# A change to a kernel

A Trainium2 kernel in raw Bass. Each change is traced through the code before it is run; then its result is given, and at the end why.

## The inputs

From the reference program:

~~~python
D_MODEL = 1024
BATCH = 1
SEQ = 512
DEPTH = 4
N_MIXERS = 3
HEAD_DIM = 64
N_HEADS = D_MODEL // HEAD_DIM
Q_BLOCK = 128
NSA_KV_GROUPS = 4
NSA_CMP_LEN = 32
NSA_CMP_STRIDE = 16
NSA_CMP_HIDDEN = 256
NSA_SEL_LEN = 64
NSA_TOP_N = 16
NSA_WINDOW = 512
NSA_IN_DIM = N_HEADS * HEAD_DIM + 6 * NSA_KV_GROUPS * HEAD_DIM + 3 * N_HEADS
SB_IN_DIM = 3 * N_HEADS * HEAD_DIM
SWA_KV_HEADS = 2
SWA_WINDOW = 128
SWA_IN_DIM = (N_HEADS + 2 * SWA_KV_HEADS) * HEAD_DIM
D_FF = 2816
CONV_WIDTH = 3
RMS_EPS = 1e-6
NEG_INF = -1e30
SEL_FORCE = 1e4
N_NSA_LAYERS = (DEPTH + 2) // 3
N_SB_LAYERS = (DEPTH + 1) // 3
N_SWA_LAYERS = DEPTH // 3
kernel_name = "hybrid_nsa_stickbreak_swasink_convffn"
_drawn_inputs = setup_inputs
def setup_inputs(seed: int = 0) -> dict:
    key = jax.random.key(seed)
    ks = jax.random.split(key, 20)
    f32 = jnp.float32
    hd = N_HEADS * HEAD_DIM
    def nrm(k, shape, fan_in):
        return jax.random.normal(k, shape, f32) * fan_in ** -0.5
    return {
        'x': jax.random.normal(ks[0], (BATCH, SEQ, D_MODEL), f32),
        'norm_g': 1.0 + 0.1 * jax.random.normal(ks[1], (DEPTH, 4, D_MODEL), f32),
        'nsa_w_in': nrm(ks[2], (N_NSA_LAYERS, D_MODEL, NSA_IN_DIM), D_MODEL),
        'nsa_cmp_pos': 0.1 * jax.random.normal(ks[3], (N_NSA_LAYERS, 2, NSA_CMP_LEN, HEAD_DIM), f32),
        'nsa_cmp_w1': nrm(ks[4], (N_NSA_LAYERS, 2, NSA_CMP_LEN * HEAD_DIM, NSA_CMP_HIDDEN), NSA_CMP_LEN * HEAD_DIM),
        'nsa_cmp_w2': nrm(ks[5], (N_NSA_LAYERS, 2, NSA_CMP_HIDDEN, HEAD_DIM), NSA_CMP_HIDDEN),
        'nsa_w_out': nrm(ks[6], (N_NSA_LAYERS, hd, D_MODEL), hd),
        'sb_w_in': nrm(ks[7], (N_SB_LAYERS, D_MODEL, SB_IN_DIM), D_MODEL),
        'sb_w_out': nrm(ks[8], (N_SB_LAYERS, hd, D_MODEL), hd),
        'swa_w_in': nrm(ks[9], (N_SWA_LAYERS, D_MODEL, SWA_IN_DIM), D_MODEL),
        'swa_sinks': 0.5 * jax.random.normal(ks[10], (N_SWA_LAYERS, N_HEADS), f32),
        'swa_w_out': nrm(ks[11], (N_SWA_LAYERS, hd, D_MODEL), hd),
        'ffn_w_up': nrm(ks[12], (DEPTH, D_MODEL, 2 * D_FF), D_MODEL),
        'ffn_conv_w': nrm(ks[13], (DEPTH, CONV_WIDTH, 2 * D_FF), CONV_WIDTH),
        'ffn_conv_b': 0.02 * jax.random.normal(ks[14], (DEPTH, 2 * D_FF), f32),
        'ffn_w_down': nrm(ks[15], (DEPTH, D_FF, D_MODEL), D_FF),
    }
def setup_inputs(seed=0):
    import zlib
    import numpy as np
    out = dict(_drawn_inputs(seed))
    spreads = {}
    factors = {}
    for name, (base, spread) in spreads.items():
        noise = np.random.default_rng([zlib.crc32(name.encode()), seed]).standard_normal(out[name].shape)
        drawn = base * np.exp(spread * noise) if base else spread * noise
        out[name] = jnp.asarray(drawn.astype(out[name].dtype))
    for name, factor in factors.items():
        out[name] = (out[name] * factor).astype(out[name].dtype)
    return out
~~~

## The kernel

This version passes the check below. Parts that the changes do not touch are left out, as marked.

~~~python
from contextlib import ExitStack
import numpy as np
import concourse.bass as bass
from concourse import mybir
F32 = mybir.dt.float32
F32R = mybir.dt.float32r
ALU = mybir.AluOpType
ACT = mybir.ActivationFunctionType
AX_X = mybir.AxisListType.X
P = 128
D = 1024
T = 512
DC = D // P
TC = T // P
TH = T // 2
DEPTH = 4
# ... lines 17 to 19 left out
R = H // G
SG = 2
DFF = 2816
FC = DFF // P
# ... lines 24 to 31 left out
AHEAD = 3
UP_PANELS = FC // 2
UP_UNITS = 4 * UP_PANELS
DOWN_UNITS = FC
# ... lines 36 to 43 left out
class Marks:
    def __init__(self, sem, start=0):
        self.sem, self.n, self.off, self.first = sem, start, None, start
    def then(self, ins):
        ins.then_inc(self.sem, 1)
        self.n += 1
        return self.n if self.off is None else self.off + self.n
# ... lines 51 to 56 left out
def at(i, step, n):
    return n if i is None else i * step + n
class Plan:
    def __init__(self, kinds):
        self.kinds = kinds
        self.mix_u, self.out_u, self.up_u, self.down_u = [], [], [], []
        self.mix_p, self.out_p, self.up_p, self.down_p = [], [], [], []
        u = p = 0
        for kind in kinds:
# ... lines 66 to 69 left out
            self.up_u.append(u)
            self.down_u.append(u + UP_UNITS)
            u += UP_UNITS + DOWN_UNITS
            self.mix_p.append(p)
            self.out_p.append(p + MIX_PANELS[kind] if kind else p)
# ... lines 75 to 77 left out
            self.down_p.append(p + UP_PANELS)
            p += UP_PANELS + 2
        self.units = u
def hybrid_layers(nc, ins, out, kinds=KIND):
    plan = Plan(kinds)
    base0 = (nc.sbuf_base + 63) // 64 * 64
    with ExitStack() as ctx:
        def sem(name):
            return ctx.enter_context(nc.semaphore(name))
# ... lines 87 to 100 left out
        xh = fixed("xh", [P, DC, T], F32R)
        xl = fixed("xl", [P, DC, T], F32R)
# ... lines 103 to 106 left out
        ones = small("ones", [P, P], F32)
        norm_g = small("norm_g", [P, DEPTH * 4, DC], F32)
        conv_w = small("conv_w", [P, 3, 2 * FC], F32)
        conv_b = small("conv_b", [P, 2 * FC], F32)
        eps = small("eps", [P, 1], F32)
        gg = small("gg", [P, 2 * DEPTH - 1], F32)
        rt = small("rt", [P, TC], F32)
        rb = small("rb", [P, T], F32)
        t_start = small.at
        ffn_t = Space(t_start, t_start + 16 * K + 256)
        ident = Space(t_start + 16 * K + 256, small.end)("ident", [P, P], F32)
        xo = ffn_t("xo", [P, 4, T + 2], F32)
        cv = ffn_t("cv", [P, 4, T], F32)
        norm_t = Space(t_start, small.end)
        sq = norm_t("sq", [P, 4, T], F32)
        ss = norm_t("ss", [P, T], F32)
        rn = norm_t("rn", [P, T], F32)
        dh = norm_t("dh", [P, 2, T], F32)
        arena = Space(A_, T_)
        ah = arena("ah", [P, FC, T], F32R)
        al = arena("al", [P, FC, T], F32R)
        mix_u = Space(A_, T_)("mix_u", [P, 4, T], F32)
        ffn_u = Space(24 * K, 32 * K)("ffn_u", [P, 4, T], F32)
        psum = ctx.enter_context(nc.psum_tensor("psum", [P, 8, 512], F32))
        consts_landed = sem("consts_landed")
        conv_landed = sem("conv_landed")
        x_landed = [sem(f"x_landed{k}") for k in range(DC // 2)]
        raw_landed = [sem(f"raw_landed{k}") for k in range(RING)]
        hi_done = sem("hi_done")
        split_done = sem("split_done")
        bank_done = sem("bank_done")
        qb_done = sem("qb_done")
        units_done = sem("units_done")
        evac_v = sem("evac_v")
        evac_s = sem("evac_s")
        ones_set = sem("ones_set")
        v_chain = sem("v_chain")
        s_chain = sem("s_chain")
        g_chain = sem("g_chain")
        sq_done = sem("sq_done")
        ss_done = sem("ss_done")
        ssum_done = sem("ssum_done")
        r_done = sem("r_done")
        sqa_done = sem("sqa_done")
        ssq_done = sem("ssq_done")
        hg_done = sem("hg_done")
        x0_done = sem("x0_done")
        xa_done = sem("xa_done")
# ... lines 155 to 160 stand in the diff
        ssh_done = sem("ssh_done")
        rsum_done = sem("rsum_done")
        rsum_read = sem("rsum_read")
        rb_done = sem("rb_done")
        zeros_set = sem("zeros_set")
        xo_done = sem("xo_done")
        tap_done = sem("tap_done")
        conv_done = sem("conv_done")
        silu_done = sem("silu_done")
        prod_done = sem("prod_done")
        ah_done = sem("ah_done")
        a_ready = sem("a_ready")
        out_landed = sem("out_landed")
        v_after, s_after = [0], [0]
        for kind in kinds:
            for reads in (MIX_READS[kind] + [(1, 0)] * 2 if kind else []) + [(1, 0)] * UP_PANELS + [(1, 0)] * 2:
                v_after.append(v_after[-1] + reads[0])
                s_after.append(s_after[-1] + reads[1])
        def panel_free(pe, p, i=None, step=0):
            if p >= 2:
                pe.wait_ge(evac_v, at(i, step, v_after[p - 1]))
                if s_after[p - 1]:
                    pe.wait_ge(evac_s, s_after[p - 1])
        def bank(p, o):
            return psum[:, 4 * (p % 2) + o, :]
        def load_unit(sp, src, u, i=None):
            if u >= RING or i is not None:
                sp.wait_ge(split_done, at(i, 4, u - RING + 1))
            sp.dma_start(w_raw[:, u % RING, :], src).then_inc(raw_landed[u % RING], 16)
        def load_units(sp, w, first, u0, count, done=0):
            head = min(count, RING)
            for k in range(done, head):
                load_unit(sp, w[first + k], u0 + k)
            turns = (count - head) // RING
            if turns:
                with sp.Fori(0, turns) as i:
                    for k in range(RING):
                        load_unit(sp, w[RING * i + (first + head + k)], u0 + head + k, i)
            for k in range(head + RING * turns, count):
                load_unit(sp, w[first + k], u0 + k)
        def split_hi(act, u, i=None):
            if u >= plan.units:
                return
            act.wait_ge(raw_landed[u % RING], at(i, 16, 16 * (u // RING + 1)))
            if u >= RING or i is not None:
                act.wait_ge(units_done, at(i, 4, u - RING + 1))
            nc.scalar.activation(w_hi[:, u % RING, :], w_raw[:, u % RING, :], ACT.Copy).then_inc(hi_done, 1)
        def split_lo(dve, u, i=None):
# ... lines 209 to 213 left out
        def split_his(act, u, count):
            count = min(count, plan.units - AHEAD - u)
            turns = count // 4 if count >= 8 else 0
            if turns:
                with act.Fori(0, turns) as i:
                    for k in range(4):
                        split_hi(act, u + k + AHEAD, i)
            for k in range(4 * turns, count):
                split_hi(act, u + k + AHEAD)
        def split_los(dve, u, count):
            count = min(count, plan.units - AHEAD - u)
            turns = count // 4 if count >= 8 else 0
            if turns:
                with dve.Fori(0, turns) as i:
                    for k in range(4):
                        split_lo(dve, u + k + AHEAD, i)
            for k in range(4 * turns, count):
                split_lo(dve, u + k + AHEAD)
# ... lines 232 to 245 left out
        def first_panel(pe, p, u0, n):
            panel_free(pe, p)
            for j in range(4):
# ... lines 249 to 251 left out
                for k in range(2):
                    c = 2 * j + k
                    parts = [(0, T)] if c or n == 0 else [(0, TH), (TH, T)]
                    for lo, hi in parts:
                        if hi < T:
                            pe.wait_ge(xa_done, n)
                        else:
                            pe.wait_ge(xh_done, 8 * n + c + 1)
                        pe.wait_ge(split_done, u + 1)
                        for o in range(4):
                            if o == 3 and hi < T:
                                pe.wait_ge(r_done, 2 * n)
                            nc.tensor.matmul(bank(p, o)[:, lo:hi], wh[:, k, o, :], xh[:, c, lo:hi], start=(c == 0 and lo == 0), stop=False,
                                             skip_group_check=True)
                            nc.tensor.matmul(bank(p, o)[:, lo:hi], wl[:, k, o, :], xh[:, c, lo:hi], start=False, stop=False,
                                             skip_group_check=True)
                    pe.wait_ge(x_ready, 8 * n + c + 1)
                    for o in range(4):
                        mm = nc.tensor.matmul(bank(p, o), wh[:, k, o, :], xl[:, c, :], start=False, stop=(c == DC - 1),
                                              skip_group_check=True)
                mm.then_inc(units_done, 1)
        def after_rsum(pe, p, u0, n, by_token):
# ... lines 274 to 277 left out
            for j in range(4):
                pe.wait_ge(split_done, u0 + j + 1)
                unit_matmuls(p, u0 + j, lambda k: xh[:, 2 * j + k, :], lambda k: xl[:, 2 * j + k, :], j == 0, j == 3) if j else first_by_bank(p, u0, sums_taken)
        def first_by_bank(p, u, before):
            wh = w_hi[:, u % RING, :].rearrange("p (k o c) -> p k o c", k=2, c=P)
            wl = w_lo[:, u % RING, :].rearrange("p (k o c) -> p k o c", k=2, c=P)
            for o in range(4):
                before(o)
                for k in range(2):
                    nc.tensor.matmul(bank(p, o), wh[:, k, o, :], xh[:, k, :], start=(k == 0), stop=False)
                    nc.tensor.matmul(bank(p, o), wl[:, k, o, :], xh[:, k, :], start=False, stop=False)
                    mm = nc.tensor.matmul(bank(p, o), wh[:, k, o, :], xl[:, k, :], start=False, stop=False)
            mm.then_inc(units_done, 1)
        def x_panel(pe, p, u0, n, i=None, step=0, turn=4, ready=None, banks=None, before=None):
            panel_free(pe, p, i, step)
            for j in range(4):
# ... lines 294 to 298 left out
                unit_matmuls(p, pe_u, lambda k: xh[:, 2 * j + k, :], lambda k: xl[:, 2 * j + k, :], j == 0, j == 3,
# ... lines 300 to 309 left out
        def act_rb(act, ch, n, p, by_token):
            act.wait_ge(rsum_done, n + 1)
            if by_token:
                act.wait_ge(s_chain, ch.then(nc.scalar.activation(rt[:], bank(p, 2)[:, 0:TC], ACT.Ln, bias=eps[:])))
                nc.scalar.activation(rt[:], rt[:], ACT.Exp, scale=-0.5)
# ... lines 315 to 317 left out
            nc.scalar.activation(rb[:], rb[:], ACT.Exp, scale=-0.5).then_inc(rb_done, 1)
        def pe_post(pe, s, p):
            panel_free(pe, p + 1)
            for a in range(2):
                half = slice(TH * a, TH * a + TH)
                pe.wait_ge(ssq_done, 3 * (s + 1))
                nc.tensor.matmul(mean_half(p, a), ones[:], ss[:, half], start=True, stop=False)
                if a == 0:
                    pe.wait_ge(sqa_done, s + 1)
                else:
                    pe.wait_ge(sq_done, 8 * (s + 1))
                nc.tensor.matmul(mean_half(p, a), ones[:], sq[:, 3, half], start=False, stop=True).then_inc(ssum_done, 1)
        def mean_half(p, a):
            return bank(p + 1, 2 + a)[:, 0:TH]
        def act_squares(act, s, half, p, u_end):
            if half:
                act.wait_ge(ss_done, s + 1)
                if s < 2 * len(kinds) - 1:
                    nc.scalar.activation(dh[:, 1, :], h[:, 0, :], ACT.Copy, scale=norm_g[:, 2 * s + 2, 0:1]).then_inc(hg_done, 1)
            for o in range(4):
                if o < 3:
                    act.wait_ge(bank_done, 6 * s + 3 * half + o + 1)
                else:
                    act.wait_ge(units_done, u_end)
                if half and o == 3:
                    nc.scalar.activation(sq[:, 3, 0:TH], bank(p, 3)[:, 0:TH], ACT.Square).then_inc(sqa_done, 1)
                    nc.scalar.activation(sq[:, 3, TH:T], bank(p, 3)[:, TH:T], ACT.Square).then_inc(sq_done, 1)
                else:
                    nc.scalar.activation(sq[:, o, :], bank(p, o), ACT.Square).then_inc(sq_done, 1)
        def dve_take_u(dve, s, p, u):
            for o in range(4):
                dve.wait_ge(sq_done, 8 * s + o + 1)
                nc.vector.tensor_copy(u[:, o, :], bank(p, o)).then_inc(u_done, 1)
            dve.wait_ge(u_done, 4 * (s + 1))
            dve.sem_inc(evac_v, 1)
        def dve_sum_squares(dve, s):
            dve.wait_ge(ss_done, s + 1)
            for o in range(3):
                dve.wait_ge(sq_done, 8 * s + 5 + o)
                dve.wait_ge(ssq_done, 3 * s + o)
                nc.vector.tensor_tensor(ss[:], ss[:], sq[:, o, :], ALU.add).then_inc(ssq_done, 1)
        def pool_sum_squares(pool, ch, s):
            pool.wait_ge(sq_done, 8 * s + 2)
            m = ch.then(nc.gpsimd.tensor_tensor(ss[:], sq[:, 0, :], sq[:, 1, :], ALU.add))
            pool.wait_ge(sq_done, 8 * s + 3)
            pool.wait_ge(g_chain, m)
            m = ch.then(nc.gpsimd.tensor_tensor(ss[:], ss[:], sq[:, 2, :], ALU.add))
            pool.wait_ge(sq_done, 8 * s + 4)
            pool.wait_ge(g_chain, m)
            nc.gpsimd.tensor_tensor(ss[:], ss[:], sq[:, 3, :], ALU.add).then_inc(ss_done, 1)
        def act_rn(act, ch, s, p):
            for a in range(2):
                half = slice(TH * a, TH * a + TH)
# ... lines 371 to 380 stand in the diff
                    dve.wait_ge(x_landed[c // 2], 16)
                    low(c)
                    if c % 2:
                        split_lo(dve, c // 2)
                return
            def update(c):
                if c < 4:
                    src, d = u[:, c, :], dh[:, c % 2, :]
# ... lines 389 to 395 stand in the diff
                    if c >= 2:
                        dve.wait_ge(h_done, 8 * s + c - 1)
                    update(c)
                dve.wait_ge(h_done, 8 * s + DC)
                dve.sem_inc(evac_v, 1)
                return
            for a in range(2):
                half = slice(TH * a, TH * a + TH)
                dve.wait_ge(r_done, 2 * s + a + 1)
                m = ch.then(nc.vector.scalar_tensor_tensor(dh[:, 0, half], u[:, 0, half], gg[:, s:s + 1], rn[:, half], ALU.mult, ALU.mult))
                dve.wait_ge(hg_done, s + 1)
                dve.wait_ge(v_chain, m)
                nc.vector.tensor_tensor(dh[:, 0, half], dh[:, 0, half], dh[:, 1, half], ALU.add).then_inc(x0_done, 1)
            dve.wait_ge(x0_done, 2 * (s + 1))
            update(1)
            dve.wait_ge(xh_done, 8 * (s + 1) + 1)
            nc.vector.tensor_tensor(xl[:, 0, :], dh[:, 0, :], xh[:, 0, :].bitcast(F32), ALU.subtract).then_inc(x_ready, 1)
            dve.wait_ge(x_ready, 8 * (s + 1) + 1)
            update(2)
            low(1)
            dve.wait_ge(h_done, 8 * s + 2)
# ... lines 417 to 436 stand in the diff
                    high(c)
                    square(c, c)
                    if c % 2:
                        split_hi(act, c // 2)
                return
            for a in range(2):
                half = slice(TH * a, TH * a + TH)
                act.wait_ge(x0_done, 2 * s + a + 1)
                x = nc.scalar.activation(xh[:, 0, half], dh[:, 0, half], ACT.Copy)
                if a == 0:
                    x.then_inc(xa_done, 1)
                else:
                    x.then_inc(xh_done, 1)
            for k, c in enumerate((1, 2, 3, 0, 4, 5, 6, 7)):
                act.wait_ge(h_done, 8 * s + k + 1)
# ... lines 452 to 457 stand in the diff
            pool.wait_ge(sqh_done, 8 * (s + 1) + 4)
            nc.gpsimd.tensor_tensor(ss[:], sq[:, 0, :], sq[:, 1, :], ALU.add).then_inc(ssh_done, 2)
            for c in range(2, DC):
                pool.wait_ge(sqh_done, 8 * (s + 1) + c + 1)
                pool.wait_ge(ssh_done, 8 * (s + 1) + c)
                nc.gpsimd.tensor_tensor(ss[:], ss[:], sq[:, c % 4, :], ALU.add).then_inc(ssh_done, 1)
        def pe_ffn(pe, l, n):
            u0, p0 = plan.up_u[l], plan.up_p[l]
            first_panel(pe, p0, u0, n)
            pe_rsum(pe, n, p0 + 1, False)
            after_rsum(pe, p0 + 1, u0 + 4, n, False)
            x_panel(pe, p0 + 2, u0 + 8, n)
            with pe.Fori(0, (UP_PANELS - 3) // 2) as i:
                for k in range(2):
                    x_panel(pe, p0 + 3 + k, u0 + 12 + 4 * k, n, i, 2, 8)
            for half in range(2):
                d0, p = plan.down_u[l] + FC // 2 * half, plan.down_p[l] + half
                s = 2 * l + 1 if kinds[0] else l
                panel_free(pe, p)
                turns = (FC // 2 - 2) // 4
                def down_unit(k, i=None):
                    pe.wait_ge(a_ready, at(i, 8, FC * l + 2 * k + 2))
                    off = (lambda q: 2 * k + q) if i is None else (lambda q: 8 * i + (2 * k + q))
                    unit_products(pe, p, d0 + k, lambda q: ah[:, off(q), :], lambda q: al[:, off(q), :],
                                  k == 0, k == FC // 2 - 1, i)
                down_unit(0)
                with pe.Fori(0, turns) as i:
                    for k in range(1, 5):
                        down_unit(k, i)
                for k in range(1 + 4 * turns, FC // 2):
                    down_unit(k)
            pe_post(pe, s, p)
        def act_ffn_panel(act, l, p, i, steps):
            n4 = at(i, 8, 4 * (UP_PANELS * l + p))
            n2 = at(i, 4, 2 * (UP_PANELS * l + p))
            col = at(i, 4, 2 * p)
            if 0 in steps:
                if i is None or p == 0:
                    act.wait_ge(conv_landed, 32 * (l + 1))
                for q in (0, 1, 2, 3):
                    o = (0, 2, 1, 3)[q]
                    cc = col + (q // 2) + FC * (q % 2)
                    act.wait_ge(xo_done, n4 + (q + 1))
                    nc.scalar.activation(cv[:, o, :], xo[:, o, 2:T + 2], ACT.Identity, bias=conv_b[:, bass.ds(cc, 1)],
                                         scale=conv_w[:, 2, bass.ds(cc, 1)]).then_inc(tap_done, 1)
            if 1 in steps:
                for a in range(2):
                    act.wait_ge(conv_done, n4 + (2 * a + 1))
                    nc.scalar.activation(cv[:, a, :], cv[:, a, :], ACT.Silu).then_inc(silu_done, 1)
            if 2 in steps:
                for a in range(2):
                    act.wait_ge(prod_done, n2 + (a + 1))
                    nc.scalar.activation(ah[:, bass.ds(col + a, 1), :], cv[:, 2 + a, :], ACT.Copy).then_inc(ah_done, 1)
        def dve_ffn_panel(dve, ch, l, p, i, steps):
# ... lines 512 to 515 left out
            if 0 in steps:
                dve.wait_ge(units_done, at(i, 8, plan.up_u[l] + 4 * (p + 1)))
# ... lines 518 to 526 left out
            for a in range(2):
                if 1 + a in steps:
                    marks = []
                    for o in (a, 2 + a):
                        cc = col + (a + FC * (o // 2))
                        dve.wait_ge(tap_done, n4 + (2 * a + o // 2 + 1))
                        marks.append(ch.then(nc.vector.scalar_tensor_tensor(
                            cv[:, o, :], xo[:, o, 1:T + 1], conv_w[:, 1, bass.ds(cc, 1)], cv[:, o, :], ALU.mult, ALU.add)))
                    for o, m in zip((a, 2 + a), marks):
                        cc = col + (a + FC * (o // 2))
                        dve.wait_ge(v_chain, m)
                        nc.vector.scalar_tensor_tensor(
                            cv[:, o, :], xo[:, o, 0:T], conv_w[:, 0, bass.ds(cc, 1)], cv[:, o, :], ALU.mult, ALU.add).then_inc(conv_done, 1)
# ... lines 540 to 550 left out
        def act_ffn(act, ch, l, n, s):
            u0 = plan.up_u[l]
# ... lines 553 to 556 left out
            with act.Fori(0, (UP_PANELS - 1) // 2) as i:
                for k in range(2):
                    for j in range(4):
                        c = u0 + 4 * (k + 1) + j + AHEAD
# ... lines 561 to 564 left out
            d0 = plan.down_u[l]
            split_his(act, d0, FC // 2 + 2)
            act_squares(act, s, 0, plan.down_p[l], d0 + FC // 2)
            split_his(act, d0 + FC // 2 + 2, FC // 2 - 2)
            act_squares(act, s, 1, plan.down_p[l] + 1, d0 + FC)
        def split_hi8(act, u, i):
            act.wait_ge(raw_landed[u % RING], i * 32 + 16 * (u // RING + 1))
            act.wait_ge(units_done, i * 8 + (u - RING + 1))
            nc.scalar.activation(w_hi[:, u % RING, :], w_raw[:, u % RING, :], ACT.Copy).then_inc(hi_done, 1)
# ... lines 574 to 577 left out
        def dve_ffn(dve, ch, l, n, s):
            u0 = plan.up_u[l]
# ... lines 580 to 585 left out
            with dve.Fori(0, (UP_PANELS - 1) // 2) as i:
                ch.enter(i, 8)
                for k in range(2):
                    for j in range(4):
                        c = u0 + 4 * (k + 1) + j + AHEAD
# ... lines 591 to 594 left out
            d0 = plan.down_u[l]
            split_los(dve, d0, FC // 2 + 2)
            dve_take_u(dve, s, plan.down_p[l], ffn_u)
            split_los(dve, d0 + FC // 2 + 2, FC // 2 - 2)
# ... lines 599 to 750 left out
        def sp_mixer(sp, l, kind):
# ... lines 752 to 754 left out
            load_units(sp, w, first * j, u0, 4, 0 if l else AHEAD)
# ... lines 756 to 773 left out
        def kv_panel(pe, p, us, js=range(4), halfway=None, keys=None):
            if 0 in js:
                panel_free(pe, p)
            for j in js:
# ... lines 778 to 781 left out
                for k in range(2):
# ... lines 783 to 785 left out
                    for o in range(2):
                        mm = three(bank(p, o), wh[:, k, o * P:(o + 1) * P], wl[:, k, o * P:(o + 1) * P],
                                   xh[:, c, :], xl[:, c, :], c == 0, c == DC - 1)
                    if keys is not None and c == DC - 1:
                        mm.then_inc(keys, 1)
                    for t in range(TC):
                        tok = slice(t * P, (t + 1) * P)
                        mm = three(bank(p, 2 + t // 2)[:, 256 * (t % 2):256 * (t % 2) + 256], xh[:, c, tok], xl[:, c, tok],
# ... lines 794 to 796 left out
        def act_k(act, l, b, c0, n_o, rep=1):
            for o in range(n_o):
                act.wait_ge(kt_done, kc_before[l] + c0 + o + 1)
                for a in range(2):
                    g = 2 * o + a
                    src = ktmp[64 * a:64 * a + 64, o, :].unsqueeze(1).to_broadcast([64, rep, T])
                    for e in (a, 1 - a):
                        nc.scalar.activation(kh[b][64 * e:64 * e + 64, g * rep:(g + 1) * rep, :], src, ACT.Copy).then_inc(kh_done, 1)
# ... lines 805 to 821 left out
        def dve_q(dve, ch, l, half, p, u_end, scale, dst, banks=None):
            if banks is None:
                dve.wait_ge(units_done, u_end)
            for o in range(4):
                if banks is not None and o < 3:
                    dve.wait_ge(banks, 3 * sum(x == "swa" for x in kinds[:l]) + o + 1)
                elif banks is not None:
                    dve.wait_ge(units_done, u_end)
                x = nc.vector.scalar_tensor_tensor(dst[:, 4 * half + o, :], bank(p, o), scale, rb[:], ALU.mult, ALU.mult)
# ... lines 831 to 845 left out
        def act_v(act, ch, b, p, u_end):
            act.wait_ge(units_done, u_end)
            for t in range(TC):
                m = ch.then(nc.scalar.activation(vt[b][:, t, :, 0:DH],
                                                 bank(p, 2 + t // 2)[:, 256 * (t % 2):256 * (t % 2) + 256].rearrange("p (g d) -> p g d", d=DH),
                                                 ACT.Copy, scale=rt[:, t:t + 1]))
# ... lines 852 to 864 left out
        def heads_loop(engine, ahead, turn, late=None):
# ... lines 866 to 925 left out
        def dve_attention(dve, ch, l, kind, late=None):
# ... lines 927 to 935 left out
            def biased(it, s):
# ... lines 937 to 944 left out
                x = nc.vector.tensor_tensor_reduce(out=sp_[:, s % 4, 0:nk * P], in0=psum[:, half_of(l, s % 4), 0:nk * P], in1=away,
                                                   scale=slope(R * (it + w) + r), scalar=lowest(it, w, r) if kind == "swa" else 3e38,
                                                   op0=ALU.add, op1=ALU.min, accum_out=mins[:, c:c + 1])
# ... lines 948 to 950 left out
            def turn(it, more):
                def output(job, steps):
# ... lines 953 to 955 left out
                    if 0 in steps:
# ... lines 957 to 959 left out
                        mark[0] = ch.then(nc.vector.tensor_tensor(rs, sums, esink[:, job % 2, :], ALU.add))
# ... lines 961 to 997 left out
        def act_attention(act, l, kind, late=None):
# ... lines 999 to 1001 left out
            def queries(it, r):
# ... lines 1003 to 1008 left out
                nc.scalar.activation(qs[s_, r, :], qt[s_, 2 * it + r // 2, :], ACT.Copy, scale=1.0 / slope(R * it + r)).then_inc(qh_done, 1)
            def turn(it, more):
                def exps(s):
# ... lines 1012 to 1015 left out
                    nc.scalar.activation(sp_[:, s % 4, 0:nk * P], sp_[:, s % 4, 0:nk * P], ACT.Exp, scale=-1.0,
                                         bias=mins[:, c:c + 1]).then_inc(exp_done, 1)
                    if kind == "swa" and i == 0:
                        act.wait_ge(om_done, it * (n // 4) + (OM_FREE + j0 + job - 1))
                        nc.scalar.activation(esink[:, job % 2, :], mins[:, 4 * job:4 * job + 4], ACT.Exp, scale=1.0,
                                             bias=esink_bias(it, r)).then_inc(es_done, 1)
                def copy(s):
# ... lines 1023 to 1025 left out
                    nc.scalar.activation(pt[:, s % 2, 0:nk * P], psum[:, half_of(l, 4 + s % 2), 0:nk * P], ACT.Copy).then_inc(pts_done, 1)
# ... lines 1027 to 1116 left out
        def act_steps(act, l, window_values):
            k = nsa_before[l]
            B = STEPS * k
            def queries(it, r):
# ... lines 1121 to 1123 left out
                nc.scalar.activation(qs[s_, r, :], qt[s_, 2 * it + r // 2, :], ACT.Copy, scale=1.0 / slope(R * it + r)).then_inc(qh_done, 1)
            def exps(t):
                n = (step_of(t)[3] + 1) * P
                for a in range(2):
# ... lines 1128 to 1130 left out
                    nc.scalar.activation(v, v, ACT.Exp, scale=-1.0, bias=mins[:, c:c + 1], accum_out=rsums[:, c:c + 1]).then_inc(ne_done, 1)
            def copy(t):
# ... lines 1133 to 1137 left out
                nc.scalar.activation(pt[:, 2 * (t % 2), 0:n], psum[:, half_of(l, 4), 0:n], ACT.Copy).then_inc(nca_done, 1)
            def window_twin(g):
                a = g % 2
                act.wait_ge(kt_done, kc_before[l] + 2 + g // 2 + 1)
                nc.scalar.activation(kh[1][64 * (1 - a):64 * (1 - a) + 64, g, :], kts[1][64 * a:64 * a + 64, g // 2, :], ACT.Copy).then_inc(wkx_done, 1)
            def output(c):
                act.wait_ge(nv_done, B + 16 * (c // 2) + 12 + 4 * (c % 2))
                nc.scalar.activation(xh[:, c, :], psum[:, half_of(l, 6 + c % 2), :], ACT.Copy).then_inc(oh_done, 1)
# ... lines 1146 to 1167 left out
        def dve_steps(dve, ch, l, window_keys):
# ... lines 1169 to 1176 left out
            def biased(t):
                it, b, p, i = step_of(t)
                n = (i + 1) * P
                for a in range(2):
# ... lines 1181 to 1184 left out
                    nc.vector.tensor_tensor_reduce(out=raw_scores(t, a)[:, 0:n], in0=psum[:, half_of(l, 2 * (t % 2) + a), 0:n], in1=dist[:, T - n:T],
                                                   scale=slope(R * it + 2 * p + a), scalar=3e38, op0=ALU.add, op1=ALU.min,
# ... lines 1187 to 1203 left out
            def low(c):
                dve.wait_ge(oh_done, 8 * l + c + 1)
                nc.vector.tensor_tensor(xl[:, c, :], psum[:, half_of(l, 6 + c % 2), :], xh[:, c, :].bitcast(F32), ALU.subtract).then_inc(o_ready, 1)
# ... lines 1207 to 1227 left out
            for t in range(STEPS):
# ... lines 1229 to 1241 left out
                if x == 14:
                    low(2 * it)
                if x == 2 and it:
                    low(2 * it - 1)
            low(DC - 1)
# ... lines 1247 to 1266 left out
        def turn_bank(l, c):
            return bank(plan.out_p[l] + 1, (0, 2, 1, 3)[c % 4])
# ... lines 1269 to 1276 left out
        def act_turn_o(act, l):
            for c in range(DC):
                act.wait_ge(ott_done, DC * turned_before[l] + c + 1)
                nc.scalar.activation(xh[:, c, :], turn_bank(l, c), ACT.Copy).then_inc(oh_done, 1)
                if c in (1, 5):
                    split_hi(act, plan.out_u[l] + c // 4 + AHEAD)
        def dve_turn_o(dve, l, c):
            dve.wait_ge(oh_done, 8 * l + c + 1)
            nc.vector.tensor_tensor(xl[:, c, :], turn_bank(l, c), xh[:, c, :].bitcast(F32), ALU.subtract).then_inc(o_ready, 1)
        def pe_out(pe, l):
            p, u = plan.out_p[l], plan.out_u[l]
# ... lines 1288 to 1292 left out
            for k in range(2):
                pe.wait_ge(o_ready, 8 * l + k + 1)
                for o in range(4):
# ... lines 1296 to 1300 left out
                    mm = three(bank(p, o), wh[:, k, o, :], wl[:, k, o, :], xh[:, k, :], xl[:, k, :], k == 0, False)
# ... lines 1302 to 1304 left out
            for j in range(1, 4):
# ... lines 1306 to 1310 left out
                unit_matmuls(p, u + j, lambda k: xh[:, 2 * j + k, :], lambda k: xl[:, 2 * j + k, :], False, j == 3,
# ... lines 1312 to 1314 left out
        def act_out(act, l, done=0):
            u = plan.out_u[l]
            split_his(act, u + done, 6 - done)
            act_squares(act, 2 * l, 0, plan.out_p[l], u + 4)
            split_his(act, u + 6, 2)
            act_squares(act, 2 * l, 1, plan.out_p[l] + 1, u + 8)
        def dve_out(dve, l, done=0):
            u = plan.out_u[l]
            split_los(dve, u + done, 6 - done)
            dve_take_u(dve, 2 * l, plan.out_p[l], mix_u)
            split_los(dve, u + 6, 2)
            dve_sum_squares(dve, 2 * l)
        def pe_nsa(pe, l):
# ... lines 1328 to 1334 left out
            for c in range(DC):
                mm = three(bank(A, 3)[0:48, :], gwh[:, c, :], gwl[:, c, :], xh[:, c, :], xl[:, c, :], c == 0, c == DC - 1)
# ... lines 1337 to 1348 left out
            def queries(j):
# ... lines 1350 to 1353 left out
                unit_matmuls(B, u, lambda q: xh[:, 2 * j + q, :], lambda q: xl[:, 2 * j + q, :], j == 0, j == 3)
# ... lines 1355 to 1429 left out
        def act_nsa(act, ch, l):
# ... lines 1431 to 1434 left out
            nc.scalar.activation(gwh[:], gw[:], ACT.Copy).then_inc(gw_hi, 1)
            split_his(act, u0 + 4, 2)
            for c in range(2):
                act.wait_ge(xcf_done, 2 * k + c + 1)
                nc.scalar.activation(xch[c][:], xcf[c][:], ACT.Copy).then_inc(xch_done, 1)
# ... lines 1440 to 1454 left out
            def exps(half):
                act.wait_ge(ca_done, 2 * k + half + 1)
                v = sp_[:, 2 * half:2 * half + 2, :]
                nc.scalar.activation(v, v, ACT.Exp, scale=-1.0).then_inc(ce_done, 1)
            exps(0)
            act_v(act, ch, 0, p0 + 4, u0 + 24)
            split_hi(act, u0 + 24 + AHEAD)
# ... lines 1462 to 1466 left out
        def dve_nsa(dve, ch, l):
# ... lines 1468 to 1472 left out
            split_lo(dve, u0 + 4 + AHEAD)
# ... lines 1474 to 1485 left out
            for c in range(2):
                for g in range(G):
                    for half in range(2):
                        src = strided(u2, c, g, 8 * half)
                        pb = pos[:, c, 8 * half:8 * half + 8].unsqueeze(2).to_broadcast([P, 8, N_CMP])
                        m = ch.then(nc.vector.tensor_tensor(xcf[c][:, 8 * half:8 * half + 8, g, :], src, pb, ALU.add))
                dve.wait_ge(v_chain, m)
                dve.sem_inc(xcf_done, 1)
                if c == 0:
                    split_lo(dve, u0 + 5 + AHEAD)
# ... lines 1496 to 1499 left out
            split_lo(dve, u0 + 6 + AHEAD)
# ... lines 1501 to 1507 left out
            split_lo(dve, u0 + 20 + AHEAD)
# ... lines 1509 to 1533 left out
            split_lo(dve, u0 + 23 + AHEAD)
# ... lines 1535 to 1542 left out
            def lowered(half):
# ... lines 1544 to 1546 left out
                m = ch.then(nc.vector.tensor_tensor(v, psum[:, b2:b2 + 2, :].rearrange("p b (h n) -> p (b h) n", n=NB), v, ALU.add))
# ... lines 1548 to 1550 left out
            def weighted(half):
                v = rows(half)
                dve.wait_ge(ce_done, 2 * k + half + 1)
                dve.wait_ge(v_chain, ch.then(nc.vector.tensor_reduce(stat(0, half), v, AX_X, ALU.add)))
# ... lines 1555 to 1565 left out
            split_lo(dve, u0 + 24 + AHEAD)
            lowered(1)
            weighted(0)
            split_lo(dve, u0 + 25 + AHEAD)
# ... lines 1570 to 1572 left out
            split_lo(dve, u0 + 26 + AHEAD)
# ... lines 1574 to 1576 left out
            split_lo(dve, u0 + 27 + AHEAD)
# ... lines 1578 to 1598 left out
        def pe_swa(pe, l):
# ... lines 1600 to 1602 left out
            for j in range(2):
                u = u0 + 4 + j
                pe.wait_ge(split_done, u + 1)
                for q in range(4):
                    c = 4 * j + q
                    wk, wv = slice(256 * q, 256 * q + P), slice(256 * q + P, 256 * q + 2 * P)
                    three(bank(p0 + 1, 0), w_hi[:, u % RING, wk], w_lo[:, u % RING, wk], xh[:, c, :], xl[:, c, :], c == 0, c == DC - 1)
                    for t in range(TC):
                        tok = slice(t * P, (t + 1) * P)
                        mm = three(bank(p0 + 1, 1)[:, tok], xh[:, c, tok], xl[:, c, tok], w_hi[:, u % RING, wv],
# ... lines 1613 to 1625 left out
        def act_swa(act, ch, l):
# ... lines 1627 to 1631 left out
            for t in range(TC):
                for g in range(SG):
                    src = bank(p0 + 1, 1)[:, t * P + g * DH:t * P + (g + 1) * DH]
                    m = ch.then(nc.scalar.activation(vt[0][:, t, 2 * g:2 * g + 2, 0:DH],
                                                     src.unsqueeze(1).to_broadcast([P, 2, DH]), ACT.Copy, scale=rt[:, t:t + 1]))
# ... lines 1637 to 1643 left out
            act_attention(act, l, "swa", lambda: split_hi(act, u0 + 9 + AHEAD))
            act_turn_o(act, l)
            act_out(act, l, 2)
        def dve_swa(dve, ch, l):
# ... lines 1648 to 1650 left out
            split_lo(dve, u0 + 4 + AHEAD)
# ... lines 1652 to 1661 left out
            def late_queries():
                split_lo(dve, u0 + 9 + AHEAD)
                dve_q(dve, ch, l, 1, p0 + 2, u0 + 10, -SCALE, qt, qb_done)
            dve_attention(dve, ch, l, "swa", late_queries)
            for c in range(1, DC):
                dve_turn_o(dve, l, c)
                if c in (1, 5):
                    split_lo(dve, plan.out_u[l] + c // 4 + AHEAD)
# ... lines 1670 to 1674 left out
        def pe_sb(pe, l):
# ... lines 1676 to 1681 left out
            def value_unit(k, j):
# ... lines 1683 to 1685 left out
                for q, t in order:
                    c = 2 * j + q
                    tok, w_ = slice(t * P, (t + 1) * P), slice(512 * q, 512 * q + 512)
                    mm = three(bank(p0 + k, t), xh[:, c, tok], xl[:, c, tok], w_hi[:, u % RING, w_], w_lo[:, u % RING, w_],
# ... lines 1690 to 1750 left out
            p, u = plan.out_p[l], plan.out_u[l]
# ... lines 1752 to 1754 left out
        def act_sb(act, ch, l):
# ... lines 1756 to 1759 left out
            def values(half):
                if half == 0:
                    act.wait_ge(units_done, u0 + 20)
                for t in range(TC):
# ... lines 1764 to 1767 left out
                    x = nc.scalar.activation(sv_t[:, t, 512 * half:512 * half + 512], bank(p0 + 4 + half, t), ACT.Copy, scale=rt[:, t:t + 1])
# ... lines 1769 to 1782 left out
            def sigmoids(s):
# ... lines 1784 to 1789 left out
                nc.scalar.activation(z, z, ACT.Sigmoid, scale=-1.0).then_inc(keep_done, 1)
            def copy(s):
# ... lines 1792 to 1794 left out
                nc.scalar.activation(wt[:, s % 4, :], psum[:, half_of(l, 4 + s % 2), :], ACT.Copy).then_inc(wt_done, 1)
            def output(c):
                act.wait_ge(spv_done, n0 + 10 * (c // 2 + 1))
                nc.scalar.activation(xh[:, c, :], psum[:, half_of(l, 6 + c % 2), :], ACT.Copy).then_inc(oh_done, 1)
            for s in range(4):
                sigmoids(s)
            split_hi(act, u0 + 23 + AHEAD)
# ... lines 1802 to 1815 left out
        def dve_sb(dve, ch, l):
# ... lines 1817 to 1819 left out
            for k in range(4):
                split_lo(dve, u0 + 4 * k + 4 + AHEAD)
                dve_q(dve, ch, l, k % 2, p0 + k, u0 + 4 * k + 4, SCALE if k < 2 else 1.0, sq_t if k < 2 else sk_t)
                for j in range(5, 8):
                    split_lo(dve, u0 + 4 * k + j + AHEAD)
# ... lines 1825 to 1830 left out
            def sticks(s):
# ... lines 1832 to 1835 left out
                for q, (e, i, at_) in enumerate(parts):
                    n = (i + 1) * P
                    x = nc.vector.tensor_tensor_scan(backward(buf, at_ + q, n), backward(psum[:, half_of(l, s % 4), :], at_, n), own[:, 0:n],
                                                     0.0, ALU.mult, ALU.add)
# ... lines 1840 to 1845 left out
            def low(c):
                dve.wait_ge(oh_done, 8 * l + c + 1)
                nc.vector.tensor_tensor(xl[:, c, :], psum[:, half_of(l, 6 + c % 2), :], xh[:, c, :].bitcast(F32), ALU.subtract).then_inc(o_ready, 1)
            for s in range(SB_TILES):
# ... lines 1850 to 1852 left out
                if s == 3:
                    split_lo(dve, u0 + 23 + AHEAD)
                if s >= 15 and s % 10 == 5:
                    low(s // 5 - 3)
                    low(s // 5 - 2)
            copy(SB_TILES - 3)
            copy(SB_TILES - 1)
            low(DC - 2)
            low(DC - 1)
# ... lines 1862 to 1880 left out
            {"nsa": dve_nsa, "swa": dve_swa, "sb": dve_sb}[kind](dve, ch, l)
        def pool_mixer(pool, ch, l, kind):
            if kind == "nsa":
                pool_nsa(pool, l)
            if kind == "sb":
                pool_sb(pool, l)
        block = ctx.enter_context(nc.Block())
        with_mix = kinds[0] is not None
        per = 2 if with_mix else 1
        @block.sync
        def _(sp):
            sp.dma_start(norm_g[:], ins["norm_g"]).then_inc(consts_landed, 16)
            sp.dma_start(ident[:], ins["ident"]).then_inc(consts_landed, 16)
            for k in range(DC // 2):
                sp.dma_start(h[:, 2 * k:2 * k + 2, :], ins["x"][:, 2 * k:2 * k + 2, :]).then_inc(x_landed[k], 16)
                if k < AHEAD:
                    load_unit(sp, ins[kinds[0] + "_in" if kinds[0] else "w_up"][k], k)
            for l, kind in enumerate(kinds):
                if l:
                    sp.wait_ge(conv_done, 4 * UP_PANELS * l)
                sp.dma_start(conv_w[:], ins["conv_w"][:, 3 * l:3 * l + 3, :]).then_inc(conv_landed, 16)
                sp.dma_start(conv_b[:], ins["conv_b"][:, l, :]).then_inc(conv_landed, 16)
                if kind:
                    sp_mixer(sp, l, kind)
                load_units(sp, ins["w_up"], UP_UNITS * l, plan.up_u[l], UP_UNITS, 0 if l or kind else AHEAD)
                load_units(sp, ins["w_down"], DOWN_UNITS * l, plan.down_u[l], DOWN_UNITS)
            last = per * len(kinds) - 1
            for c in range(DC):
                sp.wait_ge(h_done, 8 * last + c + 1)
                sp.dma_start(out[:, c, :], h[:, c, :]).then_inc(out_landed, 16)
            sp.wait_ge(out_landed, 16 * DC)
        @block.tensor
        def _(pe):
            pe.sem_inc(pv_done, 1)
            pe.wait_ge(ones_set, 1)
            for l, kind in enumerate(kinds):
                if kind:
                    pe_mixer(pe, l, kind)
                pe_ffn(pe, l, per * l + per - 1)
        @block.scalar
        def _(act):
            ch = Marks(s_chain)
            nc.scalar.preload_act_table_set(LN_EXP)
            act.wait_ge(ones_set, 1)
            act.wait_ge(consts_landed, 32)
            act_update(act, -1, 0)
            for l, kind in enumerate(kinds):
                last = l == len(kinds) - 1
# ... lines 1929 to 1940 stand in the diff
            dve.sem_inc(om_done, OM_FREE)
            nc.vector.memset(eps[:], EPS)
            nc.vector.memset(ones[:], 1.0 / D).then_inc(ones_set, 1)
            dve.wait_ge(consts_landed, 32)
            nc.vector.tensor_tensor(gg[:], norm_g[:, 1:15:2, 0:1].rearrange("p s o -> p (s o)"),
                                    norm_g[:, 2:16:2, 0:1].rearrange("p s o -> p (s o)"), ALU.mult).then_inc(gg_done, 1)
            dve.wait_ge(gg_done, 1)
            dve_update(dve, ch, -1, None, None, None, None, 0)
            for l, kind in enumerate(kinds):
                last = l == len(kinds) - 1
                if kind:
                    dve_mixer(dve, ch, l, kind)
                    dve_update(dve, ch, 2 * l, mix_u, plan.out_p[l] + 1, plan.up_u[l] + AHEAD, 4 * l + 1, 4 * l + 2)
                s = per * l + per - 1
                dve_ffn(dve, ch, l, s, s)
                dve_update(dve, ch, s, ffn_u, plan.down_p[l] + 1, plan.down_u[l] + FC + AHEAD, 4 * l + 3, None if last else 4 * l + 4)
        @block.gpsimd
        def _(pool):
            ch = Marks(g_chain)
            pool.sem_inc(oa_done, OM_FREE)
            pool_h_squares(pool, -1)
            for l, kind in enumerate(kinds):
                last = l == len(kinds) - 1
                if kind:
                    pool_mixer(pool, ch, l, kind)
                    pool_sum_squares(pool, ch, 2 * l)
                    pool_h_squares(pool, 2 * l)
                s = per * l + per - 1
                pool_ffn(pool, l)
                pool_sum_squares(pool, ch, s)
                if not last:
                    pool_h_squares(pool, s)
def units(w):
    k, n = w.shape
    return w.reshape(k // 256, 2, P, n // 512, 512).transpose(3, 0, 2, 1, 4).reshape(-1, P, 1024)
def layout(x, norm_g, nsa_w_in, nsa_cmp_pos, nsa_cmp_w1, nsa_cmp_w2, nsa_w_out, sb_w_in, sb_w_out,
           swa_w_in, swa_sinks, swa_w_out, ffn_w_up, ffn_conv_w, ffn_conv_b, ffn_w_down):
    a = {}
    a["x"] = x[0].T.reshape(DC, P, T).transpose(1, 0, 2)
    a["norm_g"] = norm_g.reshape(DEPTH * 4, DC, P).transpose(2, 0, 1)
    a["conv_w"] = ffn_conv_w.reshape(DEPTH * 3, 2 * FC, P).transpose(2, 0, 1)
    a["conv_b"] = ffn_conv_b.reshape(DEPTH, 2 * FC, P).transpose(2, 0, 1)
    up = ffn_w_up.reshape(DEPTH, DC // 2, 2, P, 2, UP_PANELS, 256)
    a["w_up"] = up.transpose(0, 5, 1, 3, 2, 4, 6).reshape(-1, P, 1024)
    w1 = nsa_cmp_w1.reshape(-1, 2, 4, 4, P, CMP_HID).transpose(0, 1, 2, 4, 3, 5).reshape(-1, 8, P, 1024)
    a["nsa_in"] = np.zeros((len(w1) * 28, P, 1024), np.float32)
    for j, w in enumerate(nsa_w_in):
        u = units(w[:, :2560])
# ... lines 1989 to 2025 left out
def kernel(**inputs):
# ... lines 2027 to 2030 left out
    arrays.update(constants())
# ... lines 2032 to 2038 left out
~~~

## The check

Each version is built for the chip and then run in the instruction-level simulator with its race detector on. The run must end, and the outputs must be finite and agree with the reference within bounds. A version can fail by a data race, a semaphore race, a deadlock, NaN or inf, wrong values, a read of memory that it has not written, or a refusal by the build. The simulator fills memory that was never written with NaN and refuses most reads of bytes that still belong to an earlier tile. The race detector takes semaphore waits and drains, with what follows from them, as order. Queue order serves between TensorE's matmuls and transposes, except in the row-tile case below; on another engine it does not order a compute instruction's write after an earlier compute instruction's read, whatever the distance. It also counts as data races, when nothing orders them, two engines on one PSUM bank and 32-partition quadrant, reads included; two matmuls from different row tiles of one tiling mode into one bank and quadrant; and two Pool instructions in which different Q7 cores both read or both write the same 16 partitions, the cores being counted from each operand's start partition. A wait on an engine's compute instruction covers its earlier compute instructions. Most reads of SBUF or PSUM bytes last written under another tensor's name are refused, padding included.

## Change 1, to the kernel above

~~~diff
--- before.py
+++ after.py
@@ -155,6 +155,7 @@
         gg_done = sem("gg_done")
         u_done = sem("u_done")
         h_done = sem("h_done")
+        hs_done = sem("hs_done")
         xh_done = sem("xh_done")
         x_ready = sem("x_ready")
         sqh_done = sem("sqh_done")
@@ -371,10 +372,12 @@
                 act.wait_ge(ssum_done, 2 * s + a + 1)
                 act.wait_ge(s_chain, ch.then(nc.scalar.activation(rn[:, half], mean_half(p, a), ACT.Ln, bias=eps[:])))
                 nc.scalar.activation(rn[:, half], rn[:, half], ACT.Exp, scale=-0.5).then_inc(r_done, 1)
+        def fresh(p, c):
+            return h[:, c, :] if p is None or c < 4 else bank(p, c - 4)
         def dve_update(dve, ch, s, u, p, u_split, g_post, g_pre):
             def low(c):
                 dve.wait_ge(xh_done, 8 * (s + 1) + c + 1)
-                nc.vector.scalar_tensor_tensor(xl[:, c, :], h[:, c, :], norm_g[:, g_pre, c:c + 1],
+                nc.vector.scalar_tensor_tensor(xl[:, c, :], fresh(p, c), norm_g[:, g_pre, c:c + 1],
                                                xh[:, c, :].bitcast(F32), ALU.mult, ALU.subtract).then_inc(x_ready, 1)
             if u is None:
                 for c in range(DC):
@@ -389,7 +392,8 @@
                 else:
                     src = d = bank(p, c - 4)
                 dve.wait_ge(v_chain, ch.then(nc.vector.scalar_tensor_tensor(d, src, norm_g[:, g_post, c:c + 1], rn[:], ALU.mult, ALU.mult)))
-                nc.vector.tensor_tensor(h[:, c, :], h[:, c, :], d, ALU.add).then_inc(h_done, 1)
+                new = h[:, c, :] if g_pre is None else fresh(p, c)
+                nc.vector.tensor_tensor(new, h[:, c, :], d, ALU.add).then_inc(h_done, 1)
             if g_pre is None:
                 dve.wait_ge(r_done, 2 * s + 2)
                 for c in range(DC):
@@ -417,20 +421,22 @@
             update(3)
             low(2)
             split_lo(dve, u_split)
+            low(3)
             update(0)
-            for c in range(4, DC):
-                dve.wait_ge(h_done, 8 * s + c)
+            update(4)
+            for c in range(5, DC):
                 update(c)
                 low(c - 1)
             low(DC - 1)
+            dve.wait_ge(hs_done, 4 * (s + 1))
             dve.sem_inc(evac_v, 1)
-        def act_update(act, s, g_pre, u_split=None):
+        def act_update(act, s, g_pre, u_split=None, p=None):
             def high(c):
-                nc.scalar.activation(xh[:, c, :], h[:, c, :], ACT.Copy, scale=norm_g[:, g_pre, c:c + 1]).then_inc(xh_done, 1)
+                nc.scalar.activation(xh[:, c, :], fresh(p, c), ACT.Copy, scale=norm_g[:, g_pre, c:c + 1]).then_inc(xh_done, 1)
             def square(k, c):
                 if k >= 4:
                     act.wait_ge(ssh_done, 8 * (s + 1) + k - 3)
-                nc.scalar.activation(sq[:, k % 4, :], h[:, c, :], ACT.Square).then_inc(sqh_done, 1)
+                nc.scalar.activation(sq[:, k % 4, :], fresh(p, c), ACT.Square).then_inc(sqh_done, 1)
             if s < 0:
                 for c in range(DC):
                     act.wait_ge(x_landed[c // 2], 16)
@@ -452,6 +458,8 @@
                 if c:
                     high(c)
                 square(k, c)
+                if c >= 4:
+                    nc.scalar.activation(h[:, c, :], fresh(p, c), ACT.Copy).then_inc(hs_done, 1)
                 if k == 0:
                     split_hi(act, u_split)
         def pool_h_squares(pool, s):
@@ -1929,12 +1937,12 @@
                 if kind:
                     act_mixer(act, ch, l, kind)
                     act_rn(act, ch, 2 * l, plan.out_p[l] + 1)
-                    act_update(act, 2 * l, 4 * l + 2, plan.up_u[l] + AHEAD)
+                    act_update(act, 2 * l, 4 * l + 2, plan.up_u[l] + AHEAD, plan.out_p[l] + 1)
                 s = per * l + per - 1
                 act_ffn(act, ch, l, s, s)
                 act_rn(act, ch, s, plan.down_p[l] + 1)
                 if not last:
-                    act_update(act, s, 4 * l + 4, plan.down_u[l] + FC + AHEAD)
+                    act_update(act, s, 4 * l + 4, plan.down_u[l] + FC + AHEAD, plan.down_p[l] + 1)
         @block.vector
         def _(dve):
             ch = Marks(v_chain)
~~~

### Trace

**Step 1. Hunks in the diff's order.**
- Hunk 1 adds the semaphore `hs_done`.
- Hunk 2 adds `fresh(p, c)`. It is `h[:, c, :]` for c < 4 or p None, else PSUM `bank(p, c - 4)`. `low(c)` in `dve_update` now reads it.
- Hunk 3: `update(c)` writes its sum to `new`, which is `fresh(p, c)` unless `g_pre is None`.
- Hunk 4 moves `low(3)` before `update(0)`, takes `update(4)` out of the loop, drops the waits on `h_done` at `8 * s + c` for c = 4..7, and adds a wait on `hs_done` at `4 * (s + 1)` before `sem_inc(evac_v, 1)`. `act_update` gains `p`, and `high` and `square` read `fresh(p, c)`.
- Hunk 5: for c >= 4 ScalarE copies `fresh(p, c)` to `h[:, c, :]` and increments `hs_done`.
- Hunk 6 passes `plan.out_p[l] + 1` or `plan.down_p[l] + 1` as `p` on ScalarE.

**Step 2. Do both engines name the same banks?** VectorE is called with `plan.out_p[l] + 1` and `plan.down_p[l] + 1`, ScalarE now with the same. `bank(p, o)` is bank 4 * (p % 2) + o, so c = 4..7 are four banks of one half. At s = -1 `p` is None on both sides, so the first split still reads `h`. The names agree.

**Step 3. Are the new operands legal?** `nc.vector.tensor_tensor(new, h[:, c, :], d, ALU.add)` with c = 4 has `new` = `d` = bank(p, 0). It has one SBUF input and one PSUM input, and the output is fp32 in PSUM. VectorE may take at most one PSUM tensor input, which holds. `low(4)` reads one PSUM tensor and `xh` in SBUF. ScalarE reads PSUM fp32. In the sum, `d` was written by the scalar_tensor_tensor just before, and `dve.wait_ge(v_chain, ...)` stands between. The bytes are initialised under the name `psum`. All legal.

**Step 4. Counts by hand, s = 0.** `h_done` goes 1 (update 1), 2 (update 2), 3 (update 3), 4 (update 0), 5 (update 4), up to 8. ScalarE walks (1, 2, 3, 0, 4, 5, 6, 7) and waits for 8s+k+1, so k = 4 waits for 5, the sum of chunk 4. `xh_done` starts at 8 from s = -1. Half 1 of chunk 0 gives 9, `high(1)` 10, `high(2)` 11, `high(3)` 12, `high(4)` 13. `low(3)` waits for 8 + 4 = 12.

Can the earlier `low(3)` deadlock? `high(3)` needs `h_done` 3, which is update(3), issued before it. On ScalarE the two squares before it have k < 4 and do not wait for `ssh_done`. `split_hi(u_split)` waits on a landed weight and on units of earlier panels, and the old `low(2)` already stood behind it. No cycle arises.

**Step 5. The removed `h_done` waits.** Does anything rely on them? update(0) rewrites `dh[:, 0, :]`, last read by the sum of update(2). `low(2)` waits for `xh_done` 11, which ScalarE posts after its wait for `h_done` 2, so that read is finished. `update(4)` touches bank(p, 0) and reads `h[:, 4, :]`, not `dh`, so the sum of update(0) need not be finished. Updates 5 to 7 use separate banks. `low(c)` reads chunk c after `xh_done`, which follows `h_done` of that chunk. These waits were not needed for the printed reads.

**Step 6. Who reads bank(p, 0) once chunk 4 is summed?** ScalarE, at k = 4, issues three reads in order:
- `high(4)`, which increments `xh_done` to 13;
- `square(4, 4)`, after `act.wait_ge(ssh_done, 8 * (s + 1) + k - 3)`, so 9;
- the copy to `h[:, 4, :]`, which increments `hs_done`.

VectorE in trip c = 5 runs `update(5)` on bank(p, 1), then `low(4)`: `dve.wait_ge(xh_done, 8 * (s + 1) + c + 1)`, which is 13, then a read of bank(p, 0).

Does something order `low(4)` with ScalarE's second and third reads? The value 13 covers `high(4)` and ScalarE's earlier work only. The square and the copy come after it. In the other direction `low(4)` increments `x_ready`, which ScalarE does not wait for in `act_update`. The square's own wait on `ssh_done` comes from GpSimd, whose condition is `sqh_done`, a ScalarE count, so it brings in nothing of `low(4)`. The next ScalarE wait, `h_done` for chunk 5, follows both reads and is posted before `low(4)` anyway.

Nothing closes this one. VectorE and ScalarE read the same bank over all 128 partitions, so on all four quadrants, with no order. The Trainium skill's PSUM page says ScalarE-read with VectorE-read in one bank and quadrant raises the collision too, and that readers then mostly get wrong data.

**Step 7. Middle and last trip.** In trip c = 6, `low(5)` waits for 14 from `high(5)`, and `square(5, 5)` and the copy of bank(p, 1) are still free to run. After the loop `low(7)` waits for 16 from `high(7)`, against `square(7, 7)` and the copy of bank(p, 3). The `hs_done` wait stands after `low(DC - 1)`, too late to separate any pair. Before the change these ScalarE and VectorE reads went to `h` in SBUF, where two reads do not conflict.

**Step 8. `hs_done` and `h`.** Each update that is not the last adds four, so 4(s+1) is right at s = 0, 1, 2. The copy overwrites `h[:, c, :]` after the VectorE sum read it, ordered by `h_done`. The last update has `g_pre` None, writes `h` itself, and follows earlier `hs_done` waits. The output DMAs read it after `h_done`.

**Step 9. Release of the half.** `sem_inc(evac_v, 1)` now follows the issue of `low(7)`, which reads bank(p, 3), without waiting for its completion. In the FFN path the next panel uses the other half, and its `pe.wait_ge(x_ready, 8 * n + c + 1)` up to c = 7 covers `low(7)` before the later panel reuses this half. Mixer entry lines are left out, so that path remains unsettled.

**Step 10. Weighing.** Counts, operands and initialisation hold. The double reading of banks p,0 to p,3 is unordered on every schedule and appears in the first non-initial update. The forecast is a data race in the form of a PSUM bank conflict, first between VectorE's `low(4)` and ScalarE's `square(4, 4)` or its copy to `h`.

Verdict before the run: it fails with a data race (chance of passing: 4 in 100).

### Result

The version failed with a data race.

~~~text
PsumBankConflict: PSUM bank conflict (core 0): DVE READ(psum) and the earlier Activation READ(psum) both use PSUM bank 4, partitions 0-31, and nothing orders them: the earlier instruction is Activation instruction #317 and engine DVE is only synchronized with Activation instructions through #315.
Prior Instruction I-13865 : ACT Activation out=[dt.float32@h_49_set+2048:[[4096, 128], [1, 512]]] in=[dt.float32@psum_set+2048:[[4096, 128], [1, 512]], 0, 1, 0] func=ActivationFunctionType.Copy  update:S[hs_done]++1
Current Instruction I-18188 : DVE TensorScalarPtr wait:S[xh_done]>=13 out=[dt.float32r@xl_51_set+2048:[[4096, 128], [1, 512]]] in=[dt.float32@psum_set+2048:[[4096, 128], [1, 512]], dt.float32@norm_g_56_set+20:[[128, 128], [1, 1]], dt.float32@xh_50_set+2048:[[4096, 128], [1, 512]]] op0=AluOpType.mult reverse0=False op1=AluOpType.subtract reverse1=False apply_transpose=False is_tensor_scalar_addr=False is_scalar_tensor_tensor=True is_tensor_tensor_scan=False negate_second_output=False  update:S[x_ready]++1
~~~

## Trying a fix

Steps 6 and 7 found it. The message's prior instruction is the copy posting `hs_done`, Activation #317; DVE's `xh_done` wait for 13 covers Activation only through #315. A repair needs `low(c)` ordered after that copy; the release also lacks a wait for `low(7)`, as step 9 noted.

~~~diff
--- before.py
+++ after.py
@@ -378,4 +378,6 @@
             def low(c):
                 dve.wait_ge(xh_done, 8 * (s + 1) + c + 1)
+                if p is not None and c >= 4:
+                    dve.wait_ge(hs_done, 4 * s + c - 3)
                 nc.vector.scalar_tensor_tensor(xl[:, c, :], fresh(p, c), norm_g[:, g_pre, c:c + 1],
                                                xh[:, c, :].bitcast(F32), ALU.mult, ALU.subtract).then_inc(x_ready, 1)
@@ -429,5 +431,5 @@
                 low(c - 1)
             low(DC - 1)
-            dve.wait_ge(hs_done, 4 * (s + 1))
+            dve.wait_ge(x_ready, 8 * (s + 2))
             dve.sem_inc(evac_v, 1)
         def act_update(act, s, g_pre, u_split=None, p=None):
~~~

For c = 4 to 7 at s = 0 the new waits are 1 to 4, so each bank's three ScalarE reads finish before `low(c)`. ScalarE's squares need only GpSimd counts fed by earlier squares, so no cycle arises. `low(7)` now waits for all four copies, making the old final wait redundant; `x_ready` reaches 16 after s = 0 and guards the release. A hidden conflict in left-out mixer entry lines is the remaining risk. Chance of passing: 88 in 100.

The patched version passed the check.

The pass confirms that ordering `low(c)` after the copy removes the conflict; the patched version was not run on a chip. The patch cures the fault and keeps the sums in PSUM. It gives up the overlap of `low(c)` with ScalarE's square and copy of the same chunk. The `x_ready` wait before the release was not tested alone, so the pass does not show it was needed; the mixer entry lines behind that risk are left out.

## Why change 1 failed

The deciding rule is in the check and on the Trainium skill's PSUM page: two engines may not use one bank and quadrant unordered, reads included. In the kernel before the change `high`, `square` and `low` read the updated chunks from `h` in SBUF, where two reads do not conflict; the copy to `h`, which the message names, is new with the change. A chip would be harmed when the reads overlap: the page measured error 1004 and mostly wrong data for colliding readers (this kernel not run there).

The trace in hindsight. Steps 6 and 7 decided it, and their orders and counts hold. One sentence of step 7 is too wide: it says that before the change "these ScalarE and VectorE reads" went to `h`, which is true of the square and of `low(c)` but not of the copy, which did not exist then. Step 8 lists s = 0, 1, 2; if every default kind is a mixer, `per` is 2 and the non-last updates run on to s = 6, where 4(s+1) holds as well. Step 9's "the next panel uses the other half" rests, after a mixer, on the left-out line that fills `up_p`. Its open question about the release stays open, because the patched version adds a wait there.

To carry over. When values that two engines read move from SBUF to PSUM, list every access to each bank and quadrant on each engine and check that every pair on two engines is ordered, in one direction or the other. A count posted by the first of several reads does not order the ones after it.
